# A change to a kernel

A Trainium2 kernel in raw Bass. Each change is traced through the code before it is run; then its result is given, and at the end why.

## The inputs

From the reference program:

~~~python
D_MODEL = 1024
BATCH = 1
SEQ = 1024
DEPTH = 2
DEC_BATCH = 8
DEC_SEQ = 8
PAST_LEN = 512
PAGE_SIZE = 128
N_META = 16
N_EVEN = (DEPTH + 1) // 2
N_ODD = DEPTH // 2
CONV_A_CH = D_MODEL // 2
CONV_A_WIDTH = 31
N_HEADS_B = 8
HEAD_DIM_B = (D_MODEL // 2) // N_HEADS_B
ATT_B_CH = N_HEADS_B * HEAD_DIM_B
Q_BLOCK = 128
FORGET_BIAS_INIT = 3.0
SCONV_CH = D_MODEL // 2
SCONV_WIDTH = 3
POOL_CH = D_MODEL // 2
POOL_WINDOWS = (2, 4, 8, 16)
N_POOL_GROUPS = len(POOL_WINDOWS)
POOL_GROUP_CH = POOL_CH // N_POOL_GROUPS
POOL_HIST = max(POOL_WINDOWS) - 1
D_FF = ((8 * D_MODEL // 3 + 255) // 256) * 256
EVEN_IN = 2 * CONV_A_CH + 3 * ATT_B_CH + N_HEADS_B
EVEN_MIX = CONV_A_CH + ATT_B_CH
ODD_IN = 3 * SCONV_CH + POOL_CH
ODD_MIX = SCONV_CH + POOL_CH
DEEPNORM_ALPHA = float((2 * DEPTH) ** 0.25)
DEEPNORM_BETA = float((8 * DEPTH) ** -0.25)
LN_EPS = 1e-5
kernel_name = "hybrid_conformer_fox_shortconv_pool_step"
~~~

The reference program's inputs, by name, type and shape:

~~~text
x_prompt: float32 [1, 1024, 1024]
x_sample: float32 [8, 8, 1024]
cache_k: float32 [40, 1, 128, 8, 64]
cache_v: float32 [40, 1, 128, 8, 64]
cache_logf: float32 [40, 1, 128, 8]
page_table: int32 [8, 4]
state_conv_a: float32 [8, 1, 30, 512]
state_sconv: float32 [8, 1, 2, 512]
state_pool: float32 [8, 1, 15, 512]
meta_tokens: float32 [16, 1024]
w_in_even: float32 [1, 1024, 2568]
b_forget: float32 [1, 8]
w_dw_a: float32 [1, 31, 512]
b_dw_a: float32 [1, 512]
ln_a_g: float32 [1, 512]
ln_a_b: float32 [1, 512]
w_out_even: float32 [1, 1024, 1024]
w_in_odd: float32 [1, 1024, 2048]
w_sconv: float32 [1, 3, 512]
w_pool_mix: float32 [1, 4, 128, 128]
pool_scale: float32 [1, 512]
w_out_odd: float32 [1, 1024, 1024]
ln_mix_g: float32 [2, 1024]
ln_mix_b: float32 [2, 1024]
w_ffn_gate: float32 [2, 1024, 2816]
w_ffn_up: float32 [2, 1024, 2816]
w_ffn_down: float32 [2, 2816, 1024]
ln_ffn_g: float32 [2, 1024]
ln_ffn_b: float32 [2, 1024]
~~~

## The kernel

This version passes the check below. Parts that the changes do not touch are left out, as marked.

~~~python
from contextlib import ExitStack
import numpy as np
import concourse.bass as bass
from concourse import mybir
F32 = mybir.dt.float32
F32R = mybir.dt.float32r
I32 = mybir.dt.int32
ALU = mybir.AluOpType
ACT = mybir.ActivationFunctionType
AX_X = mybir.AxisListType.X
P = 128
D = 1024
KT = D // P
META, SEQ = 16, 1024
TP = META + SEQ
NS, NQ = 8, 8
T = TP + NS * NQ
NC = 3
C = T // NC
HALF = D // 2
HT = HALF // P
NH, HD = 8, 64
CW, SW, PW = 31, 3, 16
HA, HS, HP = CW - 1, SW - 1, PW - 1
FF = 2816
NG = FF // P // 2
PAGE, NPAGE = 128, 4
PAST = PAGE * NPAGE
KS = PAST + NQ
ALPHA = float(4 ** 0.25)
EPS = 1e-5
NEG = -float(2 ** 100)
NTT = (T + P - 1) // P
EA, ES, EP = HA + TP + NS * (HA + NQ), HS + TP + NS * (HS + NQ), HP + TP + NS * (HP + NQ)
R_DW, R_BDW, R_LAG, R_LAB, R_SC, R_PS = 0, 31, 32, 33, 34, 37
# ... lines 36 to 40 left out
ST_FF1 = ST_OUT1 + 4
ST_END = ST_FF1 + 3 * NG
GU_UG, GU_QKV, GU_FF0 = 0, 12, 30
GU_ODD = GU_FF0 + 6 * NG
GU_FF1 = GU_ODD + 24
DN_OUT0, DN_FF0 = 0, 24
DN_OUT1 = DN_FF0 + 24 * NG
# ... lines 48 to 53 stand in the diff
    k[:, K_ID:K_ID + P] = np.eye(P)
    k[:, K_O1024:K_O1024 + P] = 1.0 / D
    k[:, K_O512:K_O512 + P] = 1.0 / HALF
    i = np.arange(P)
    k[:, K_MASK:K_MASK + P] = np.where(i[None, :] > i[:, None], NEG, 0.0)
    q = np.arange(64) % NQ
    k[:64, K_MS:K_MS + NQ] = np.where(np.arange(NQ)[None, :] > q[:, None], NEG, 0.0)
# ... lines 61 to 72 left out
def build(nc, t):
    ctx = ExitStack()
    with ctx:
        def at(name, off, shape, dt=F32):
            n = int(np.prod(shape[1:])) * 4
            assert off % 32 == 0 and off + n <= 229344, (name, off, n)
            return nc.alloc_sbuf_tensor_at(name, shape, dt, offset=off), (off + n + 31) // 32 * 32
# ... lines 80 to 83 left out
        PTB, o = at("PTB", o, [1, NS * NPAGE], I32)
        BF, o = at("BF", o, [NH, 8])
        assert o <= 21120
# ... lines 87 to 89 left out
        AH, o = at("AH", A0, [P, KT, T], F32R)
        AL, B0 = at("AL", o, [P, KT, T], F32R)
        R0 = B0 + 12 * T * 4
        QKV, _ = at("QKV", B0, [P, 12, T])
        AEXT, o = at("AEXT", R0, [P, HT, EA])
        CACC, _ = at("CACC", o, [P, T])
        STA, o = at("STA", B0 + 11 * T * 4, [HA, HALF])
        STB, _ = at("STB", o, [NS * NQ, HALF])
        S, o = at("S", R0 + 26400, [P, 2, C])
        HF, _ = at("HF", o, [P, 2, C])
        ACMP, _ = at("ACMP", o, [P, HT, NS, NQ])
        SELC, _ = at("SELC", o, [P, NS, NH, NQ])
        WFR, o = at("WFR", R0 + 32288, [P, KT, NH])
        WFH, o = at("WFH", o, [P, KT, NH], F32R)
        WFL, o = at("WFL", o, [P, KT, NH], F32R)
        LFR, o = at("LFR", o, [P, NPAGE, NS, NH])
        HH, o = at("HH", B0, [P, 2, T], F32R)
        HL, o = at("HL", o, [P, 2, T], F32R)
        Y, o = at("Y", o, [P, KT, T])
        SQ, o = at("SQ", R0, [P, KT, C])
# ... lines 110 to 119 stand in the diff
        SIN, o = at("SIN", o, [P, 2, HALF])
        STG, o = at("STG", A0, [P, 4, HALF])
        LFZ, o = at("LFZ", o, [NH, 3, T])
        LFC, o = at("LFC", o, [NH, TP])
        LCH, o = at("LCH", o, [NH, TP], F32R)
        LCL, o = at("LCL", o, [NH, TP], F32R)
        LFO, o = at("LFO", o, [P, NTT, NH])
# ... lines 127 to 131 left out
        assert o >= stage_end
# ... lines 133 to 139 left out
        assert o <= B0
        KR, o = at("KR", A0, [P, 2, NPAGE, HALF])
        VR, o = at("VR", o, [P, 2, NPAGE + 1, HALF])
        KTS, o = at("KTS", o, [P, 2, HT, KS])
        PSA, o = at("PSA", o, [64, 2, KS])
        PTS, o = at("PTS", o, [P, 2, NPAGE + 1, 64])
        QBD, o = at("QBD", o, [P, 2, 328])
        LFS, o = at("LFS", o, [64, KS])
        KBS, o = at("KBS", o, [P, KS])
        SLS, o = at("SLS", o, [P, 2, 64])
        CQ2, o = at("CQ2", o, [P, NQ])
        ST5, o = at("ST5", o, [64, 2, 8])
        assert o <= B0
        MIX, o = at("MIX", B0, [P, HT, ES + T + EP])
        YEXT, BG, PEXT = MIX[:, :, 0:ES], MIX[:, :, ES:ES + T], MIX[:, :, ES + T:]
        assert (ES + T + EP) * 4 <= 4 * T * 4
        T1, o = at("T1", o, [P, EP + 1])
        T2, o = at("T2", o, [P, EP + 1])
        DH, o = at("DH", o, [P, T], F32R)
        WMR, _ = at("WMR", o, [P, HT, P])
        DL, o = at("DL", o, [P, T], F32R)
# ... lines 161 to 163 left out
        assert o <= R0 + 26400
        WMH, o = at("WMH", R0 + 29344, [P, HT, P], F32R)
        WML, o = at("WML", o, [P, HT, P], F32R)
        DF = (T1, T2, T1, T2)
        YO, _ = at("YO", A0, [P, 4, D])
        PS = ctx.enter_context(nc.psum_tensor("PS", [P, 8, 512], F32))
        XT = nc.dram_tensor("x_spill", [P, KT, T], F32, kind="Internal").ap()
        LFD = nc.dram_tensor("lf_spill", [NS * NH, NQ], F32, kind="Internal").ap()
        IDN = CST[:, K_ID:K_ID + P]
        ONES_D, ONES_H = CST[:, K_O1024:K_O1024 + P], CST[:, K_O512:K_O512 + P]
# ... lines 174 to 183 left out
        def row(k, r):
            return PRT[:, k % HT, r + k // HT:r + k // HT + 1]
# ... lines 186 to 195 left out
        acmp_ready, sta_sent, acc_step, acc_done, conv_done = (sem("acmp_ready"), sem("sta_sent"), sem("acc_step"),
                                                              sem("acc_done"), sem("conv_done"))
# ... lines 198 to 213 left out
        sqk_done, snm, sexp, src_, spn = sem("sqk_done"), sem("snm"), sem("sexp"), sem("src_"), sem("spn")
        spt_done, spt_ready, spv_done, satt = sem("spt_done"), sem("spt_ready"), sem("spv_done"), sem("satt")
        la_sum, la_mean, la_cen, la_sq, la_sum2, la_var, la_sd, la_rs, la_nrm, la_act, la_hi = (
            sem("la_sum"), sem("la_mean"), sem("la_cen"), sem("la_sq"), sem("la_sum2"), sem("la_var"), sem("la_sd"),
            sem("la_rs"), sem("la_nrm"), sem("la_act"), sem("la_hi"))
        m_ready, y_in = sem("m_ready"), [sem(f"y_in{i}") for i in range(KT)]
# ... lines 220 to 261 left out
        def chunk(c):
            return slice(c * C, (c + 1) * C)
# ... lines 264 to 271 left out
        def _(sp):
            def load(n, pos, src):
                sp.wait_ge(w_lo, n - 3)
                sp.dma_start(raw_cols(pos) if len(src.shape) == 3 else RAW[:, pos, :], src).then_inc(w_loaded[pos], 16)
# ... lines 276 to 278 left out
            for i in range(NTT):
                if i >= 3:
                    sp.wait_ge(t_done, 2 * (i - 2))
                for r, n, name, first in token_pieces(i):
                    sp.dma_start(XIN[r:r + n, i % 3, :], xsrc[name][first:first + n, :]).then_inc(s_xin[i % 3], 16)
# ... lines 284 to 316 left out
            def pages(s, j, wait):
# ... lines 318 to 321 left out
                for g, r in enumerate(rows):
                    sp.dma_start(KR[:, j, g, :], t["cache_k"][bass.ds(r, 1)].rearrange("a e p h d -> (a e p) (h d)")).then_inc(kr_in[j], 16)
                if wait:
                    sp.wait_ge(spv_done, s)
                for g, r in enumerate(rows):
                    sp.dma_start(VR[:, j, g, :], t["cache_v"][bass.ds(r, 1)].rearrange("a e p h d -> (a e p) (h d)")).then_inc(vr_in[j], 16)
                sp.dma_start(VR[0:NQ, j, NPAGE, :], vs[bass.ds(s, 1)].rearrange("s q n -> (s q) n")).then_inc(vr_in[j], 16)
# ... lines 329 to 333 left out
            def residual(layer):
                sp.wait_ge(m_ready, 12 * (layer + 1))
# ... lines 336 to 365 left out
        def _(gp):
# ... lines 367 to 378 left out
            gp.memset(AEXT[:, :, 0:HA], 0.0).then_inc(ext_zero, 1)
# ... lines 380 to 385 left out
            with gp.Fori(0, NS) as s:
                for g in range(NPAGE):
                    r = gp.value_load(PTB[0:1, bass.ds(s * NPAGE + g, 1)], min_val=0, max_val=t["cache_logf"].shape[0] - 1)
                    gp.dma_start(LFR[:, g, bass.ds(s, 1), :].rearrange("p a h -> p (a h)"),
                                 t["cache_logf"][bass.ds(r, 1)].rearrange("a e p h -> (a e p) h")).then_inc(lfr_in, 16)
            gp.wait_ge(gu_free, 2 + GU_QKV)
            for k in range(HT):
                gp.tensor_copy(ACMP[:, k, :, :], sample_cols(AEXT, HA, k)).then_inc(acmp_ready, 1)
# ... lines 394 to 398 left out
            for k in range(HT):
                gp.wait_ge(acc_done, k + 1)
                gp.tensor_copy(AEXT[:, k, 0:T], CACC[:]).then_inc(conv_done, 1)
# ... lines 402 to 405 left out
            gp.dma_start(LFD.rearrange("(s h) q -> h s q", s=NS), by_seq(LFZ[:, 2, TP:T])).then_inc(lfd_sent, 16)
            gp.wait_ge(conv_done, HT)
# ... lines 408 to 422 left out
            gp.sem_inc(ab_open, 1)
            with gp.Fori(0, 2) as it:
                for a, h2, j, i, m, n, _, _ in ATT:
                    gp.wait_ge(rc_ready, 36 * it + a + 1)
                    gp.nop(nofuse=True)
                    gp.tensor_scalar(PB[0:m, a % 3, 0:n], PB[0:m, a % 3, 0:n], ST4[0:m, 2, a:a + 1], 1.0,
                                     ALU.mult, ALU.mult).then_inc(pn_ready, 1)
            gp.wait_ge(att_evac, 1 + 72)
            gp.dma_start(SELC[:].rearrange("p s h q -> p (s h q)"), t["consts"][:, K_SEL:K_ALL]).then_inc(sel_in, 16)
            gp.dma_start(LFS[:, PAST:KS], LFD).then_inc(lfs_in, 16)
            gp.memset(QBD[:], 0.0).then_inc(qbd_zero, 1)
            gp.wait_ge(qbd_zero, 1)
# ... lines 435 to 458 stand in the diff
                ins.then_inc(ln_part, 1)
                gp.wait_ge(ln_part, parts[0])
            def mean_sums(ln, c):
                cc, k = chunk(c), 3 * ln + c
                gp.wait_ge(d_free, LN_DONE[ln][c])
                if k:
                    gp.wait_ge(ln_mean, k)
                partial(gp.tensor_tensor(YSM[:], Y[:, 0:2, cc], Y[:, 2:4, cc], ALU.add))
                partial(gp.tensor_tensor(YSM[:], YSM[:], Y[:, 4:6, cc], ALU.add))
                gp.tensor_tensor(YSM[:], YSM[:], Y[:, 6:8, cc], ALU.add).then_inc(ln_sum, 1)
            def square_sums(ln, c):
# ... lines 470 to 473 left out
                partial(gp.tensor_tensor(YSV[:], SQ[:, 0:2, :], SQ[:, 2:4, :], ALU.add))
                gp.wait_ge(ln_sq, 4 * k + 4)
                partial(gp.tensor_tensor(YSV[:], YSV[:], SQ[:, 4:6, :], ALU.add))
                gp.tensor_tensor(YSV[:], YSV[:], SQ[:, 6:8, :], ALU.add).then_inc(ln_sum2, 1)
            def spill(c):
                gp.wait_ge(ln_xf, 4 * (3 + c) + 4)
                gp.dma_start(XT[:, :, chunk(c)], Y[:, :, chunk(c)]).then_inc(xt_spill, 16)
# ... lines 481 to 511 left out
                    dst = t["y_prompt"][0, a - META:a - META + w, :] if a < TP else t["y_sample"].rearrange("s q d -> (s q) d")
                    gp.dma_start(dst, YO[0:w, n % 4, :]).then_inc(yo_sent[n % 4], 16)
                    n += 1
            layer_norm(3, store_y)
            for i in range(4):
                gp.wait_ge(yo_sent[i], 16 * len(range(i, sum(map(len, YPIECES)), 4)))
            gp.wait_ge(sta_sent, 16 * (1 + NS))
        @block.tensor
# ... lines 520 to 525 stand in the diff
                return pe.matmul(out, wl, xh, start=False, stop=last)
            def transposes(u, bank, pieces):
                pe.wait_ge(t_free, u + 1)
                for out, src, idn in pieces:
                    m = pe.transpose(out, src, idn)
                m.then_inc(t_done, 1)
            def gu_stage(stage, pos, unit, par, before=None):
                pe.wait_ge(w_lo, 2 * stage + 2)
                for c in range(NC):
                    if before:
                        before(c)
                    pe.wait_ge(gu_free, unit + c + 1)
                    for w in range(2):
                        out = PS[:, 2 * ((par + c) % 2) + w, 0:C]
                        for k in range(KT):
                            ks = slice(k * P, (k + 1) * P)
# ... lines 542 to 551 stand in the diff
                    pe.wait_ge(ln_sd, k)
                norm_product(ONES_D, YSM, ln_sum, ln_mean, k)
            def variance(ln, c):
                norm_product(ONES_D, YSV, ln_sum2, ln_var, 3 * ln + c)
            def gu_unit(pos, unit, par, c):
                pe.wait_ge(gu_free, unit + 1)
                for w in range(2):
                    for k in range(KT):
                        ks = slice(k * P, (k + 1) * P)
                        m = mm3(PS[:, 2 * par + w, 0:C], WHI[:, pos + w, ks], WLO[:, pos + w, ks], AH[:, k, chunk(c)], AL[:, k, chunk(c)],
                                k == 0, k == KT - 1)
                m.then_inc(gu_done, 1)
            def gu_stage(stage, pos, unit, par, before=None):
                pe.wait_ge(w_lo, 2 * stage + 2)
                for c in range(NC):
# ... lines 567 to 569 left out
            def head(ln, st, unit):
                variance(ln, 0)
                mean(ln, 1)
                for c in range(NC):
# ... lines 574 to 597 left out
            with pe.Fori(0, 2) as it:
# ... lines 599 to 619 left out
            pe.wait_ge(f_act, NC)
# ... lines 621 to 631 left out
            def scores(it, a, h2, j, i, m, n, na, nb):
# ... lines 633 to 639 left out
                for b in range((n + 511) // 512):
# ... lines 641 to 647 left out
                    mm = pe.matmul(out, QS2[:, h2, ms], KS2[:, h2, lo:hi], start=False, stop=True)
                mm.then_inc(qk_done, 1)
            def turn(it, a, h2, j, i, m, n, na, nb):
                pe.wait_ge(pn_ready, 36 * it + a + 1)
                for g in range((i + 4) // 4):
# ... lines 653 to 658 left out
                    for jt in range(4 * g, min(4 * g + 4, i + 1)):
                        kw = min(P, TP - jt * P)
                        mm = pe.transpose(PS[0:kw, 5 + g % 2, (jt - 4 * g) * P:(jt - 4 * g) * P + m], PB[0:m, a % 3, jt * P:jt * P + kw],
                                          IDN[0:m, 0:m])
                    mm.then_inc(tb_done if g == 1 else ta_done, 1)
            def values(it, a, h2, j, i, m, n, na, nb):
# ... lines 665 to 670 left out
                for jt in range(i + 1):
                    kw = min(P, TP - jt * P)
                    mm = pe.matmul(PS[0:HD, 7, 0:m], VP[0:kw, j, jt, HD * h2:HD * (h2 + 1)], PT[0:kw, a % 2, jt, 0:m],
                                   start=(jt == 0), stop=(jt == i))
                mm.then_inc(pv_done, 1)
            with pe.Fori(0, 2) as it:
# ... lines 677 to 684 left out
            pe.wait_ge(lfr_in, 16 * NS * NPAGE)
            u = TU_LFS
            transposes(u, 6, [(PS[0:64, 6, g * P:(g + 1) * P], LFR[:, g, :, :].rearrange("p s h -> p (s h)"), IDN) for g in range(NPAGE)])
            pe.wait_ge(t_free, 4 + TU_LFS + 1)
            pe.wait_ge(qbd_zero, 2)
            def turn_keys(s, j, loads):
                pe.wait_ge(kr_in[j], 64 * loads)
                for c in range(HT):
                    pe.wait_ge(kt_ready, 4 * s + c + 1)
                    for g in range(NPAGE):
                        mm = pe.transpose(PS[:, c, g * P:(g + 1) * P], KR[:, j, g, c * P:(c + 1) * P], IDN)
                    mm.then_inc(sk_done, 1)
            def sample_scores(s, j):
# ... lines 698 to 701 left out
                pe.wait_ge(sexp, s + 1)
                for b, lo, hi in ((4, 0, PAST), (5, PAST, KS)):
                    out = PS[0:64, b, 0:hi - lo]
                    for c in range(HT):
                        pe.matmul(out, QBD[:, j, 64 * c:64 * c + 64], KTS[:, j, c, lo:hi], start=(c == 0), stop=False)
                    mm = pe.matmul(out, SLS[:, j, :], KBS[:, lo:hi], start=False, stop=(b == 4))
                mm = pe.matmul(PS[0:64, 5, 0:NQ], IDN[0:64, 0:64], CST[0:64, K_MS:K_MS + NQ], start=False, stop=True)
                mm.then_inc(sqk_done, 1)
            def sample_values(s, j, loads):
                pe.wait_ge(spn, s + 1)
                pe.wait_ge(spt_ready, s + 1)
                pe.nop(nofuse=True)
                for g in range(NPAGE + 1):
                    kw = P if g < NPAGE else NQ
                    mm = pe.transpose(PS[0:kw, 6, 64 * g:64 * g + 64], PSA[:, j, g * P:g * P + kw], IDN[0:64, 0:64])
                mm.then_inc(spt_done, 1)
                pe.wait_ge(spt_ready, s + 2)
                pe.wait_ge(vr_in[j], 80 * loads)
                pe.wait_ge(satt, s + 1)
                for c in range(HT):
                    for g in range(NPAGE + 1):
                        kw = P if g < NPAGE else NQ
                        mm = pe.matmul(PS[:, 7, 16 * c:16 * c + 16], VR[0:kw, j, g, c * P:(c + 1) * P], PTS[0:kw, j, g, 16 * c:16 * c + 16],
                                       start=(g == 0), stop=(g == NPAGE))
# ... lines 726 to 746 stand in the diff
                    pe.wait_ge(w_lo, 2 * (st + q) + 2)
                    for c in range(NC):
                        pe.wait_ge(m_ready, 12 * layer + 4 * (c + 1))
                        if q == 3 and c == 2:
                            mean(2 * layer, 0)
                        for w in range(2):
                            n = 6 * q + 2 * c + w
                            pe.wait_ge(d_free, dn + n + 1)
                            for k in range(KT):
                                ks = slice(k * P, (k + 1) * P)
                                m = mm3(PS[:, 4 + n % 3, 0:C], WHI[:, pos + w, ks], WLO[:, pos + w, ks], AH[:, k, chunk(c)],
                                        AL[:, k, chunk(c)], k == 0, k == KT - 1)
                            m.then_inc(d_done, 1)
            def ffn(f):
# ... lines 761 to 763 left out
                def down(g, par, last=False):
                    pos = 2 * (st + 3 * par + 2) % 4
                    pe.wait_ge(w_lo, 2 * (st + 3 * g) + 6)
                    for c in range(NC):
# ... lines 768 to 770 left out
                        for o in range(KT):
                            n = 8 * c + o
                            pe.wait_ge(d_free, dn + 24 * g + n + 1)
                            for w in range(2):
                                os = slice(o * P, (o + 1) * P)
                                m = mm3(PS[:, 4 + n % 3, 0:C], WHI[:, pos + w, os], WLO[:, pos + w, os], HH[:, w, chunk(c)], HL[:, w, chunk(c)],
# ... lines 777 to 784 left out
                with pe.Fori(0, NG // 2 - 1) as it:
# ... lines 786 to 791 left out
            def mix(i):
# ... lines 793 to 800 left out
                for c in range(NC):
                    pe.wait_ge(mix_evac, 3 * i + c + 1)
                    mm3(PS[:, 4 + c, 0:C], WMH[:, i, :], WML[:, i, :], DH[:, chunk(c)], DL[:, chunk(c)], True, True).then_inc(mix_done, 1)
# ... lines 804 to 843 left out
        def _(act):
            act.sem_inc(exp_done, 2)
            act.sem_inc(ptb_ready, 1)
            act.sem_inc(att_evac, 1)
            act.sem_inc(kt_ready, 4)
            act.sem_inc(sexp, 1)
            act.sem_inc(spt_ready, 1)
            act.sem_inc(satt, 1)
            act.sem_inc(mix_evac, 3)
            def split(stage, pos, it2=None):
                for j in range(2):
                    n = 2 * stage + j
                    act.wait_ge(w_loaded[pos + j], 16 * it2 if it2 is not None else 16 * (n // 4 + 1))
                    act.copy(WHI[:, pos + j, :], RAW[:, pos + j, :]).then_inc(w_hi, 1)
            def loads(stage_base, it):
                return stage_base // 2 + it + 1
            def x_tile(i):
                for h in range(2):
                    u = 2 * i + h
                    act.wait_ge(t_done, u + 1)
                    src = PS[:, 4 + u % 4, :].rearrange("p (k n) -> p k n", k=4)[:, :, 0:tw[i]]
                    act.copy(AH[:, 4 * h:4 * h + 4, i * P:i * P + tw[i]], src).then_inc(x_hi, 1)
                    if i >= 2:
                        act.wait_ge(xt_sent[i % 2], 16 * (i // 2))
                    act.copy(XTT[:, i % 2, 4 * h:4 * h + 4, 0:tw[i]], src).then_inc(xt_copy, 1)
# ... lines 869 to 873 left out
            def gated(unit, par, func, s_tile, bank0_to=None):
                act.wait_ge(gu_done, unit + 1)
                act.activation(s_tile[:, par, :] if bank0_to is None else bank0_to, PS[:, 2 * par, 0:C], func).then_inc(s_ready, 1)
# ... lines 877 to 882 left out
            act.copy(WFH[:], WFR[:]).then_inc(wf_hi, 1)
# ... lines 884 to 892 left out
            act.wait_ge(f_done, NC)
            act.wait_ge(s_bf, 16)
            for c in range(NC):
                act.activation(LFZ[:, 0, chunk(c)], PS[0:NH, 4 + c, 0:C], ACT.Identity, bias=BF[:, 0:1]).then_inc(f_act, 1)
            act.wait_ge(f_act, NC)
            act.activation(LFZ[:, 1, :], LFZ[:, 0, :], ACT.Abs).then_inc(f_act, 1)
            act.wait_ge(f_act, NC + 1)
            act.activation(LFZ[:, 1, :], LFZ[:, 1, :], ACT.Exp, scale=-1.0).then_inc(f_act, 1)
            act.wait_ge(f_act, NC + 2)
            act.activation(LFZ[:, 1, :], LFZ[:, 1, :], ACT.Ln, bias=1.0).then_inc(f_act, 1)
            act.wait_ge(c_ready, 1)
            act.copy(LCH[:], LFC[:]).then_inc(c_hi, 1)
            act.wait_ge(ab_open, 1)
            act.copy(IDR[:], IDN).then_inc(idr_ready, 1)
            act.copy(MKR[:], CST[:, K_MASK:K_MASK + P]).then_inc(idr_ready, 1)
            def expo(it, a, h2, j, i, m, n, na, nb):
                base = (0, 3)[a % 2]
                act.wait_ge(nm_ready, 36 * it + a + 1)
                src = PS[0:m, base:base + (n + 511) // 512, :].rearrange("p b n -> p (b n)")[:, 0:n]
                act.activation(PB[0:m, a % 3, 0:n], src, ACT.Exp, bias=ST4[0:m, 0, a:a + 1],
                               accum_out=ST4[0:m, 1, a:a + 1]).then_inc(exp_done, 1)
            def turned(it, a, h2, j, i, m, n, na, nb):
                if i > 3:
                    act.wait_ge(tb_done, NB * it + nb + 1)
                    w = min(i + 1, 8) - 4
                    act.copy(PT[:, a % 2, 4:4 + w, 0:m], PS[:, 6, :].rearrange("p (k n) -> p k n", k=4)[:, 0:w, 0:m]).then_inc(ptb_ready, 1)
            def result(it, a, h2, j, i, m, n, na, nb):
                act.wait_ge(pv_done, 36 * it + a + 2)
                act.nop(nofuse=True)
                act.activation(QKV[HD * h2:HD * (h2 + 1), bass.ds(2 * it + j, 1), i * P:i * P + m].rearrange("p a n -> p (a n)"),
                               PS[0:HD, 7, 0:m], ACT.Copy).then_inc(att_evac, 1)
            def head_high(it, x, part):
                h2 = x % 2
                if x >= 2 and part == 0:
                    act.wait_ge(qk_done, 36 * it + 9 * (x - 1))
                    act.nop(nofuse=True)
                own, other = slice(HD * h2, HD * (h2 + 1)), slice(HD * (1 - h2), HD * (2 - h2))
                tile, out, scale = ((HT, KS1[own, h2, :], 1.0), (0, QS1[own, h2, :], HD ** -0.5), (HT, KS1[other, h2, :], 1.0),
                                    (0, QS2[0:HD, h2, :], HD ** -0.5))[part]
                src = QKV[own, bass.ds(2 * it + x // 2 + tile, 1), 0:TP].rearrange("p a n -> p (a n)")
                act.activation(out, src, ACT.Copy, scale=scale).then_inc(qk_hi, 1)
            with act.Fori(0, 2) as it:
                act.wait_ge(pv_done, 1 + 36 * it)
                act.nop(nofuse=True)
# ... lines 937 to 948 left out
            act.copy(CQ2[64:128, :], KBS[0:64, PAST:KS]).then_inc(cq_ready, 1)
            act.wait_ge(qbd_zero, 1)
            def queries(s, j):
                act.nop(nofuse=True)
                for h2 in range(2):
                    dst = QBD[HD * h2:HD * (h2 + 1), j, 8 * h2:8 * h2 + 320].rearrange("p (c x) -> p c x", x=80)[:, :, 0:NQ]
                    act.mul(dst, QKV[HD * h2:HD * (h2 + 1), 0:HT, bass.ds(TP + s * NQ, NQ)], HD ** -0.5).then_inc(qbd_ready, 1)
            def keys(s, j, cs):
                for c in cs:
                    act.wait_ge(sk_done, 4 * s + c + 1)
                    act.copy(KTS[:, j, c, 0:PAST], PS[:, c, :]).then_inc(kt_ready, 1)
            def sample_exp(s, j):
                act.wait_ge(snm, s + 1)
                act.activation(PSA[:, j, :], PS[0:64, 4:6, :].rearrange("p b n -> p (b n)")[:, 0:KS], ACT.Exp,
                               bias=ST5[:, j, 0:1], accum_out=ST5[:, j, 1:2]).then_inc(sexp, 1)
            def sample_result(s, j):
                act.wait_ge(spt_done, s + 1)
                act.copy(PTS[:, j, 0:NPAGE, :], PS[:, 6, 0:256].rearrange("p (g n) -> p g n", g=NPAGE))
                act.copy(PTS[0:NQ, j, NPAGE, :], PS[0:NQ, 6, 256:320]).then_inc(spt_ready, 1)
                act.wait_ge(spv_done, s + 2)
                act.nop(nofuse=True)
                for h2 in range(2):
                    src = PS[HD * h2:HD * (h2 + 1), 7, 0:64].rearrange("p (c x) -> p c x", x=16)[:, :, 8 * h2:8 * h2 + NQ]
                    mm = act.activation(QKV[HD * h2:HD * (h2 + 1), 0:HT, bass.ds(TP + s * NQ, NQ)], src, ACT.Copy)
                mm.then_inc(satt, 1)
            def sequence(s, j):
                queries(s + 1, 1 - j)
                keys(s + 1, 1 - j, (0, 1))
                sample_exp(s, j)
                keys(s + 1, 1 - j, (2, 3))
# ... lines 979 to 1008 stand in the diff
                    act.wait_ge(ln_sum2, k)
                for q in range(4):
                    act.wait_ge(ln_cen, 4 * k + q + 1)
                    act.activation(SQ[:, 2 * q:2 * q + 2, :], Y[:, 2 * q:2 * q + 2, chunk(c)], ACT.Square).then_inc(ln_sq, 1)
            def deviation(ln, c):
                k = 3 * ln + c
                act.wait_ge(ln_var, k + 1)
                act.activation(RSD[:, c % 2, :], PS[:, 7, 0:C], ACT.Sqrt, bias=EPS).then_inc(ln_sd, 1)
            def finish(ln, c):
                k, layer, cc = 3 * ln + c, ln // 2, chunk(c)
                g, b = ((R_MG, R_MB), (R_FG, R_FB))[ln % 2]
                for q in range(5):
                    if q < 4:
                        act.wait_ge(ln_nrm, 4 * k + q + 1)
                        for o in (2 * q, 2 * q + 1):
                            last = act.activation(Y[:, o, cc], Y[:, o, cc], ACT.Identity, bias=row(o, b + 2 * layer), scale=row(o, g + 2 * layer))
                        last.then_inc(ln_xf, 1)
                    if q and ln < 3:
                        act.wait_ge(ln_xf, 4 * k + q)
                        act.copy(AH[:, 2 * q - 2:2 * q, cc], Y[:, 2 * q - 2:2 * q, cc]).then_inc(ln_hi, 1)
            def head(ln, split_next, unit, split_after):
# ... lines 1030 to 1034 left out
                for c in range(NC):
# ... lines 1036 to 1049 left out
            def hidden(g, f, gu, j, c, u=None):
                u = 3 * j + c if u is None else u
                v, par = 66 * f + 6 * g + u, u % 2
                gated(gu + 6 * g + u, par, ACT.Silu, S)
                act.wait_ge(gu_free, 2 + gu + 6 * g + u + 1)
                act.copy(HH[:, j, chunk(c)], HF[:, par, :]).then_inc(hh_ready, 1)
            def ffn(f):
# ... lines 1057 to 1062 left out
                def group(it, par, last=False):
                    g = 2 * it + (1 if par else 2)
                    for j in range(3):
# ... lines 1066 to 1068 left out
                        for e in range(0 if last and j == 2 else 2):
                            act.wait_ge(w_loaded[2 * s1 % 4 + e], 16 * (s1 // 2 + 1) + 48 * it)
                            act.copy(WHI[:, 2 * s1 % 4 + e, :], RAW[:, 2 * s1 % 4 + e, :]).then_inc(w_hi, 1)
# ... lines 1072 to 1079 left out
            def mixed(i):
                for c in range(NC):
                    act.wait_ge(mix_done, 3 * i + c + 1)
                    act.activation(YEXT[:, i, chunk(c)], PS[:, 4 + c, 0:C], ACT.Identity, scale=row(i, R_PS)).then_inc(mix_evac, 1)
# ... lines 1084 to 1095 left out
            for i in range(HT):
# ... lines 1097 to 1100 left out
                if i == 0:
                    act.wait_ge(wm_in, 16)
                    act.copy(WMH[:], WMR[:]).then_inc(wm_hi, 1)
# ... lines 1104 to 1106 left out
                act.copy(DH[:], DF[i][:, 0:T]).then_inc(dh_ready, 1)
# ... lines 1108 to 1113 left out
            for c in range(NC):
                for q in range(4):
                    src = BG if q < 2 else YEXT
                    act.copy(AH[:, 2 * q:2 * q + 2, chunk(c)], src[:, 2 * q % 4:2 * q % 4 + 2, chunk(c)]).then_inc(la_hi, 1)
# ... lines 1118 to 1129 left out
        def _(dve):
            dve.sem_inc(t_free, 4)
            dve.sem_inc(gu_free, 2)
            dve.sem_inc(d_free, 3)
            dve.sem_inc(pta_ready, 1)
            dve.sem_inc(ot_free, 1)
            def f32(ap):
                return ap.bitcast(F32)
            def two(ap):
                return ap.unsqueeze(1).to_broadcast([P, 2, C])
            def low(out, x, hi):
                return dve.tensor_tensor(out, x, f32(hi), ALU.subtract)
            def split_slot(n, pos, j):
                dve.wait_ge(w_hi, n + j + 1)
                low(WLO[:, pos + j, :], RAW[:, pos + j, :], WHI[:, pos + j, :]).then_inc(w_lo, 1)
# ... lines 1145 to 1149 left out
            def x_tile(i):
                for h in range(2):
                    u, cols = 2 * i + h, slice(i * P, i * P + tw[i])
                    dve.wait_ge(xt_copy, u + 1)
                    src = PS[:, 4 + u % 4, :].rearrange("p (k n) -> p k n", k=4)[:, :, 0:tw[i]]
                    low(AL[:, 4 * h:4 * h + 4, cols], src, AH[:, 4 * h:4 * h + 4, cols]).then_inc(t_free, 1)
# ... lines 1156 to 1163 left out
            for i in range(2):
                u = TU_SA + i
                dve.wait_ge(t_done, u + 1)
                for k in range(HT):
                    src = PS[:, 4 + u % 4, 4 * HA * k:4 * HA * (k + 1)].rearrange("p (s e) -> p s e", s=4)
# ... lines 1169 to 1186 left out
            def taps():
                steps = 0
                for k in range(HT):
                    dve.wait_ge(ext_zero, 1)
                    dve.wait_ge(gu_free, 2 + 3 * (k + 1))
                    if k:
                        dve.wait_ge(conv_done, k)
                    for j in range(CW):
# ... lines 1195 to 1198 left out
                        if j == 0:
                            for acc, src in ((acc_p, in_p), (acc_s, in_s)):
                                dve.tensor_scalar(acc, src, row(k, R_DW), row(k, R_BDW), ALU.mult, ALU.add).then_inc(acc_step, 1)
                            steps += 2
                        elif j < CW - 1:
                            for acc, src in ((acc_p, in_p), (acc_s, in_s)):
                                dve.scalar_tensor_tensor(acc, src, row(k, R_DW + j), acc, ALU.mult, ALU.add).then_inc(acc_step, 1)
                            steps += 2
                        else:
                            dve.scalar_tensor_tensor(acc_p, in_p, row(k, R_DW + j), acc_p, ALU.mult, ALU.add)
                            dve.scalar_tensor_tensor(acc_s, in_s, row(k, R_DW + j), acc_s, ALU.mult, ALU.add).then_inc(acc_done, 1)
                        yield
            conv = taps()
            for k in range(HT):
                split_stage(k + 1)
                for c in range(NC):
                    n = 3 * k + c
                    dve.wait_ge(s_ready, n + 1)
                    to_ext(AEXT, HA, k, c, product(n % 2, S)).then_inc(gu_free, 1)
# ... lines 1218 to 1220 left out
            low(WFL[:], WFR[:], WFH[:]).then_inc(wf_lo, 1)
# ... lines 1222 to 1224 left out
            for q in range(6):
# ... lines 1226 to 1228 left out
                for c in range(NC):
                    n = 3 * q + c
                    dve.wait_ge(s_ready, GU_QKV + n + 1)
                    dve.tensor_copy(QKV[:, 2 * q + 1, chunk(c)], PS[:, 2 * (n % 2) + 1, 0:C]).then_inc(gu_free, 1)
# ... lines 1233 to 1236 left out
            dve.wait_ge(f_act, NC + 3)
            dve.scalar_tensor_tensor(LFZ[:, 2, :], LFZ[:, 0, :], 0.0, LFZ[:, 1, :], ALU.min, ALU.subtract).then_inc(lf_ready, 1)
            dve.wait_ge(lf_ready, 1)
            dve.tensor_tensor_scan(LFC[:], CST[0:NH, K_ONE:K_ONE + 1].to_broadcast([NH, TP]), LFZ[:, 2, 0:TP], 0.0,
                                   ALU.mult, ALU.add).then_inc(c_ready, 1)
            dve.wait_ge(c_hi, 1)
            low(LCL[:], LFC[:], LCH[:]).then_inc(c_lo, 1)
# ... lines 1244 to 1254 left out
            def peak(it, a, h2, j, i, m, n, na, nb):
                base = (0, 3)[a % 2]
                dve.wait_ge(qk_done, 36 * it + a + 1)
                src = PS[0:m, base:base + (n + 511) // 512, :].rearrange("p b n -> p (b n)")[:, 0:n]
                dve.tensor_reduce(ST4[0:m, 0, a:a + 1], src, AX_X, ALU.max, negate=True).then_inc(nm_ready, 1)
            def inverse(it, a, h2, j, i, m, n, na, nb):
                dve.wait_ge(exp_done, 36 * it + a + 3)
                dve.reciprocal(ST4[0:m, 2, a:a + 1], ST4[0:m, 1, a:a + 1]).then_inc(rc_ready, 1)
            def turned(it, a, h2, j, i, m, n, na, nb):
# ... lines 1264 to 1271 left out
            def head_low(it, x, part):
                h2 = x % 2
                own, other = slice(HD * h2, HD * (h2 + 1)), slice(HD * (1 - h2), HD * (2 - h2))
                if part == 0:
                    dve.wait_ge(qk_hi, 16 * it + 4 * x + 1)
                    src = QKV[own, bass.ds(2 * it + x // 2 + HT, 1), 0:TP].rearrange("p a n -> p (a n)")
                    low(KS2[0:HD, h2, :], src, KS1[own, h2, :]).then_inc(qk_lo, 1)
                elif part == 1:
                    dve.wait_ge(qk_hi, 16 * it + 4 * x + 2)
                    src = QKV[own, bass.ds(2 * it + x // 2, 1), 0:TP].rearrange("p a n -> p (a n)")
                    dve.scalar_tensor_tensor(QS1[other, h2, :], src, HD ** -0.5, f32(QS1[own, h2, :]), ALU.mult, ALU.subtract).then_inc(qk_lo, 1)
                else:
                    dve.tensor_scalar(QS2[64:96, h2, :], QBA[:], CST[0:32, bass.ds(K_MSK + 4 * it + x, 1)], None, ALU.mult).then_inc(qk_lo, 1)
            with dve.Fori(0, 2) as it:
# ... lines 1286 to 1296 left out
            dve.wait_ge(t_done, TU_LFS + 1)
            dve.tensor_copy(LFS[:, 0:PAST], PS[0:64, 6, :]).then_inc(t_free, 1)
            dve.wait_ge(t_free, 4 + TU_LFS + 1)
            dve.wait_ge(lfs_in, 16)
            dve.tensor_tensor_scan(KBS[0:64, :], CST[0:64, K_ONE:K_ONE + 1].to_broadcast([64, KS]), LFS[:], 0.0,
                                   ALU.mult, ALU.add).then_inc(cs_ready, 1)
            dve.wait_ge(sel_in, 16)
# ... lines 1304 to 1339 stand in the diff
                    ts = slice(2 * q, 2 * q + 2)
                    dve.wait_ge(ln_mean, k + 1)
                    dve.tensor_tensor(Y[:, ts, cc], Y[:, ts, cc], two(PS[:, 7, 0:C]), ALU.subtract).then_inc(ln_cen, 1)
            def normalise(ln, c):
                k, cc, rs = 3 * ln + c, chunk(c), RSD[:, c % 2, :]
                dve.wait_ge(ln_sd, k + 1)
                dve.reciprocal(rs, rs).then_inc(ln_rs, 1)
                dve.wait_ge(ln_rs, k + 1)
                for q in range(4):
                    ts = slice(2 * q, 2 * q + 2)
                    dve.wait_ge(ln_sq, 4 * k + q + 1)
                    dve.tensor_tensor(Y[:, ts, cc], Y[:, ts, cc], two(rs), ALU.mult).then_inc(ln_nrm, 1)
            def x_low(ln, c):
                k, cc = 3 * ln + c, chunk(c)
                for q in range(4):
                    ts = slice(2 * q, 2 * q + 2)
                    dve.wait_ge(ln_hi, 4 * k + q + 1)
                    low(AL[:, ts, cc], Y[:, ts, cc], AH[:, ts, cc]).then_inc(x_ready, 1)
            def head(ln, split_next, unit, split_after):
# ... lines 1359 to 1362 left out
                for c in range(NC):
# ... lines 1364 to 1372 left out
            def out_product(layer, st, dn):
                for q in range(4):
                    split_stage(st + q + 1)
                    for c in range(NC):
                        for w in range(2):
# ... lines 1378 to 1383 left out
                            y = Y[:, o, chunk(c)]
                            dve.scalar_tensor_tensor(y, y, ALPHA, PS[:, 4 + n % 3, 0:C], ALU.mult, ALU.add).then_inc(d_free, 1)
            def hidden(g, f, gu, j, c, u=None):
# ... lines 1387 to 1389 left out
                dve.tensor_tensor(HF[:, par, :], S[:, par, :], PS[:, 2 * par + 1, 0:C], ALU.mult).then_inc(gu_free, 1)
                dve.wait_ge(hh_ready, v + 1)
                low(HL[:, j, chunk(c)], HF[:, par, :], HH[:, j, chunk(c)]).then_inc(h_ready, 1)
            def down(g, f, dn, split_slot, first=False, last=False):
                for c in range(NC):
                    for o in range(KT):
# ... lines 1396 to 1400 left out
                        if first:
                            dve.scalar_tensor_tensor(y, y, ALPHA, PS[:, 4 + n % 3, 0:C], ALU.mult, ALU.add).then_inc(d_free, 1)
                        else:
                            dve.tensor_tensor(y, y, PS[:, 4 + n % 3, 0:C], ALU.add).then_inc(d_free, 1)
# ... lines 1405 to 1451 left out
            for i in range(HT):
# ... lines 1453 to 1456 left out
                if i == 0:
                    dve.wait_ge(wm_hi, 1)
                    low(WML[:], WMR[:], WMH[:]).then_inc(wm_lo, 1)
# ... lines 1460 to 1476 left out
                dve.tensor_tensor(BG[:, i, :], BG[:, i, :], T1[:, 0:T], ALU.mult).then_inc(oc_done, 1)
                src, lo = PEXT[:, i, :], 0
                for d in range(i + 1):
                    w, dst = 1 << d, (T2, T1)[d % 2]
                    step(dve.tensor_tensor(dst[:, lo + w:EP], src[:, lo + w:EP], src[:, lo:EP - w], ALU.add))
                    src, lo = dst, lo + w
                w, df = 2 << i, DF[i]
                first = src[:, HP:HP + PW]
# ... lines 1485 to 1488 left out
                dve.scalar_tensor_tensor(by_seq(df[:, TP:T]), sums, 1.0 / w, p_new, ALU.mult, ALU.subtract).then_inc(df_ready, 1)
# ... lines 1490 to 1492 left out
                low(DL[:], df[:, 0:T], DH[:]).then_inc(dl_ready, 1)
            new_rows(HT - 1)
            for c in range(NC):
                for q in range(4):
                    src = BG if q < 2 else YEXT
                    dve.wait_ge(la_hi, 12 + 4 * c + q + 1)
                    qs = slice(2 * q, 2 * q + 2)
# ... lines 1500 to 1543 left out
~~~

## The check

Each version is built for the chip and then run in the instruction-level simulator with its race detector on. The run must end, and the outputs must be finite and agree with the reference within bounds. A version can fail by a data race, a semaphore race, a deadlock, NaN or inf, wrong values, a read of memory that it has not written, or a refusal by the build. The simulator fills memory that was never written with NaN and refuses most reads of bytes that still belong to an earlier tile.

## Change 1, to the kernel above

~~~diff
--- before.py
+++ after.py
@@ -48,6 +48,7 @@
 DN_FF1 = DN_OUT1 + 24
 TU_X, TU_PAR, TU_SA, TU_A, TU_KV, TU_LF, TU_LFS, TU_ST, TU_Y = 0, 18, 19, 21, 23, 41, 42, 43, 45
 TAPS = 6
+LA = 512 - C
 ORDER = (tuple(range(9)), (0, 8, 1, 2, 3, 4, 5, 6, 7))
 def constants():
     k = np.zeros((P, K_ALL), np.float32)
@@ -110,10 +111,11 @@
         RSD, o = at("RSD", o, [P, 2, C])
         YSM, o = at("YSM", o, [P, 2, C])
         YSV, o = at("YSV", o, [P, 2, C])
-        YCA, o = at("YCA", B0 + 4 * T * 4, [P, HT, C])
+        YCA, o = at("YCA", B0 + 8 * T * 4, [P, HT, C])
         SQA, o = at("SQA", o, [P, HT, C])
         YSA, o = at("YSA", o, [P, 2, C])
         RSA, o = at("RSA", o, [P, C])
+        assert o <= R0
         XIN, o = at("XIN", B0, [P, 3, D])
         XTT, o = at("XTT", o, [P, 2, KT, P])
         PIN, o = at("PIN", o, [R_ALL, HALF])
@@ -435,24 +437,24 @@
             gp.memset(KBS[64:128, :], 1.0).then_inc(qbd_zero, 1)
             gp.wait_ge(qbd_zero, 2)
             gp.wait_ge(sel_ready, 1)
+            gp.wait_ge(conv_done, HT)
+            assert NC == NS // 2 - 1
             def new_keys(s, j):
                 gp.tensor_copy(SLS[:, j, :], SELC[:, bass.ds(s, 1), :, :].rearrange("p a h q -> p (a h q)")).then_inc(sls_ready, 1)
                 gp.tensor_copy(KTS[:, j, :, PAST:KS], QKV[:, HT:2 * HT, bass.ds(TP + s * NQ, NQ)]).then_inc(kt_new, 1)
             for j in range(2):
                 new_keys(j, j)
-            with gp.Fori(0, NS // 2 - 1) as it:
-                for j in range(2):
-                    gp.wait_ge(sqk_done, 2 * it + j + 1)
-                    new_keys(2 * it + 2 + j, j)
-            gp.wait_ge(satt, 1 + NS)
-            gp.wait_ge(conv_done, HT)
-            for c in range(NC):
-                if c:
-                    gp.wait_ge(la_var, c)
-                gp.tensor_tensor(YSA[:], AEXT[:, 0:2, chunk(c)], AEXT[:, 2:4, chunk(c)], ALU.add).then_inc(la_sum, 1)
-                gp.wait_ge(la_mean, c + 1)
-                gp.wait_ge(la_sq, 2 * (c + 1))
+            with gp.Fori(0, NC) as it:
+                cc = bass.ds(it * C, C)
+                gp.wait_ge(la_var, it + 1)
+                gp.tensor_tensor(YSA[:], AEXT[:, 0:2, cc], AEXT[:, 2:4, cc], ALU.add).then_inc(la_sum, 1)
+                gp.wait_ge(sqk_done, 2 * it + 1)
+                new_keys(2 * it + 2, 0)
+                gp.wait_ge(la_mean, it + 1)
+                gp.wait_ge(la_sq, 2 * it + 2)
                 gp.tensor_tensor(YSA[:], SQA[:, 0:2, :], SQA[:, 2:4, :], ALU.add).then_inc(la_sum2, 1)
+                gp.wait_ge(sqk_done, 2 * it + 2)
+                new_keys(2 * it + 3, 1)
             parts = [0]
             def partial(ins):
                 parts[0] += 1
@@ -520,6 +522,7 @@
         def _(pe):
             pe.sem_inc(pv_done, 1)
             pe.sem_inc(spv_done, 1)
+            pe.sem_inc(la_var, 1)
             def mm3(out, wh, wl, xh, xl, first, last):
                 pe.matmul(out, wh, xh, start=first, stop=False)
                 pe.matmul(out, wh, xl, start=False, stop=False)
@@ -542,10 +545,10 @@
                             m = mm3(out, WHI[:, pos + w, ks], WLO[:, pos + w, ks], AH[:, k, chunk(c)], AL[:, k, chunk(c)],
                                     k == 0, k == KT - 1)
                     m.then_inc(gu_done, 1)
-            def norm_product(ones, ys, s_in, s_res, k):
+            def norm_product(ones, ys, s_in, s_res, k, first=0):
                 pe.wait_ge(s_in, k + 1)
-                pe.matmul(PS[:, 7, 0:C], ones, ys[:, 0, :], start=True, stop=False)
-                pe.matmul(PS[:, 7, 0:C], ones, ys[:, 1, :], start=False, stop=True).then_inc(s_res, 1)
+                pe.matmul(PS[:, 7, first:first + C], ones, ys[:, 0, :], start=True, stop=False)
+                pe.matmul(PS[:, 7, first:first + C], ones, ys[:, 1, :], start=False, stop=True).then_inc(s_res, 1)
             def mean(ln, c):
                 k = 3 * ln + c
                 if k:
@@ -726,21 +729,16 @@
                 mm.then_inc(spv_done, 1)
             turn_keys(0, 0, 1)
             sample_scores(0, 0)
-            def sequence(s, j, it):
+            def sequence(s, j, it, beside=lambda: None):
                 turn_keys(s + 1, 1 - j, it + 1 + j)
                 sample_values(s, j, it + 1)
+                beside()
                 sample_scores(s + 1, 1 - j)
-            with pe.Fori(0, NS // 2 - 1) as it:
-                for j in range(2):
-                    sequence(2 * it + j, j, it)
+            with pe.Fori(0, NC) as it:
+                sequence(2 * it, 0, it, lambda: norm_product(ONES_H, YSA, la_sum, la_mean, it, LA))
+                sequence(2 * it + 1, 1, it, lambda: norm_product(ONES_H, YSA, la_sum2, la_var, it, LA))
             sequence(NS - 2, 0, NS // 2 - 1)
             sample_values(NS - 1, 1, NS // 2)
-            pe.wait_ge(satt, 1 + NS)
-            for c in range(NC):
-                if c:
-                    pe.wait_ge(la_sd, c)
-                norm_product(ONES_H, YSA, la_sum, la_mean, c)
-                norm_product(ONES_H, YSA, la_sum2, la_var, c)
             def out_product(layer, st, dn):
                 for q in range(4):
                     pos = 2 * (st + q) % 4
@@ -979,30 +977,28 @@
                 sample_result(s, j)
             queries(0, 0)
             keys(0, 0, range(HT))
-            with act.Fori(0, NS // 2 - 1) as it:
-                for j in range(2):
-                    sequence(2 * it + j, j)
+            with act.Fori(0, NC) as it:
+                cc = bass.ds(it * C, C)
+                sequence(2 * it, 0)
+                for q in range(2):
+                    act.wait_ge(la_cen, 2 * it + q + 1)
+                    act.activation(SQA[:, 2 * q:2 * q + 2, :], YCA[:, 2 * q:2 * q + 2, :], ACT.Square).then_inc(la_sq, 1)
+                sequence(2 * it + 1, 1)
+                act.wait_ge(la_var, it + 2)
+                act.activation(RSA[:], PS[:, 7, LA:LA + C], ACT.Sqrt, bias=EPS).then_inc(la_sd, 1)
+                act.wait_ge(la_nrm, 2 * it + 2)
+                act.nop(nofuse=True)
+                for k in range(HT):
+                    act.activation(AEXT[:, k, cc], YCA[:, k, :], ACT.Silu, bias=row(k, R_LAB), scale=row(k, R_LAG)).then_inc(la_act, 1)
             sequence(NS - 2, 0)
             sample_exp(NS - 1, 1)
             sample_result(NS - 1, 1)
+            act.wait_ge(satt, 1 + NS)
+            act.wait_ge(la_act, HT * NC)
             for c in range(NC):
-                if c:
-                    act.wait_ge(m_ready, 4 * c)
-                for q in range(2):
-                    act.wait_ge(la_cen, 2 * c + q + 1)
-                    act.activation(SQA[:, 2 * q:2 * q + 2, :], YCA[:, 2 * q:2 * q + 2, :], ACT.Square).then_inc(la_sq, 1)
-                act.wait_ge(la_var, c + 1)
-                act.activation(RSA[:], PS[:, 7, 0:C], ACT.Sqrt, bias=EPS).then_inc(la_sd, 1)
-                if c == 0:
-                    act.wait_ge(satt, 1 + NS)
-                for q in range(2):
-                    act.copy(AH[:, HT + 2 * q:HT + 2 * q + 2, chunk(c)], QKV[:, 2 * q:2 * q + 2, chunk(c)]).then_inc(la_hi, 1)
-                for k in range(HT):
-                    act.wait_ge(la_nrm, 2 * c + k // 2 + 1)
-                    act.activation(SQA[:, k, :], YCA[:, k, :], ACT.Silu, bias=row(k, R_LAB), scale=row(k, R_LAG)).then_inc(la_act, 1)
-                for q in range(2):
-                    act.wait_ge(la_act, 4 * c + 2 * q + 2)
-                    act.copy(AH[:, 2 * q:2 * q + 2, chunk(c)], SQA[:, 2 * q:2 * q + 2, :]).then_inc(la_hi, 1)
+                for q in range(4):
+                    src = AEXT if q < 2 else QKV
+                    act.copy(AH[:, 2 * q:2 * q + 2, chunk(c)], src[:, 2 * q % 4:2 * q % 4 + 2, chunk(c)]).then_inc(la_hi, 1)
             def squares(ln, c):
                 k = 3 * ln + c
                 if k:
@@ -1304,36 +1300,34 @@
             dve.wait_ge(cq_ready, 1)
             half = SELC[64:128].rearrange("p s h q -> p (s h) q")
             dve.tensor_tensor(half, half, CQ2[64:128, :].unsqueeze(1).to_broadcast([64, NS * NH, NQ]), ALU.mult).then_inc(sel_ready, 1)
-            with dve.Fori(0, NS // 2) as it:
-                for j in range(2):
-                    s = 2 * it + j
-                    dve.wait_ge(sqk_done, s + 1)
-                    dve.tensor_reduce(ST5[:, j, 0:1], PS[0:64, 4:6, :].rearrange("p b n -> p (b n)")[:, 0:KS], AX_X, ALU.max,
-                                      negate=True).then_inc(snm, 1)
-                    dve.wait_ge(sexp, s + 2)
-                    dve.reciprocal(ST5[:, j, 2:3], ST5[:, j, 1:2]).then_inc(src_, 1)
-                    dve.wait_ge(src_, s + 1)
-                    dve.tensor_scalar(PSA[:, j, :], PSA[:, j, :], ST5[:, j, 2:3], None, ALU.mult).then_inc(spn, 1)
-            for c in range(NC):
-                cc = chunk(c)
-                dve.wait_ge(la_mean, c + 1)
+            def softmax(s, j):
+                dve.wait_ge(sqk_done, s + 1)
+                dve.tensor_reduce(ST5[:, j, 0:1], PS[0:64, 4:6, :].rearrange("p b n -> p (b n)")[:, 0:KS], AX_X, ALU.max,
+                                  negate=True).then_inc(snm, 1)
+                dve.wait_ge(sexp, s + 2)
+                dve.reciprocal(ST5[:, j, 2:3], ST5[:, j, 1:2]).then_inc(src_, 1)
+                dve.wait_ge(src_, s + 1)
+                dve.tensor_scalar(PSA[:, j, :], PSA[:, j, :], ST5[:, j, 2:3], None, ALU.mult).then_inc(spn, 1)
+            with dve.Fori(0, NC) as it:
+                softmax(2 * it, 0)
+                dve.wait_ge(la_mean, it + 1)
                 for q in range(2):
                     qs = slice(2 * q, 2 * q + 2)
-                    dve.tensor_tensor(YCA[:, qs, :], AEXT[:, qs, cc], two(PS[:, 7, 0:C]), ALU.subtract).then_inc(la_cen, 1)
-                dve.wait_ge(la_sd, c + 1)
+                    dve.tensor_tensor(YCA[:, qs, :], AEXT[:, qs, bass.ds(it * C, C)], two(PS[:, 7, LA:LA + C]), ALU.subtract).then_inc(la_cen, 1)
+                softmax(2 * it + 1, 1)
+                dve.wait_ge(la_sd, it + 1)
                 dve.reciprocal(RSA[:], RSA[:]).then_inc(la_rs, 1)
-                dve.wait_ge(la_rs, c + 1)
+                dve.wait_ge(la_rs, it + 1)
                 for q in range(2):
                     qs = slice(2 * q, 2 * q + 2)
                     dve.tensor_tensor(YCA[:, qs, :], YCA[:, qs, :], two(RSA[:]), ALU.mult).then_inc(la_nrm, 1)
-                for q in range(2):
-                    qs, ks = slice(2 * q, 2 * q + 2), slice(HT + 2 * q, HT + 2 * q + 2)
+            softmax(NS - 2, 0)
+            softmax(NS - 1, 1)
+            for c in range(NC):
+                for q in range(4):
+                    src, qs = AEXT if q < 2 else QKV, slice(2 * q, 2 * q + 2)
                     dve.wait_ge(la_hi, 4 * c + q + 1)
-                    low(AL[:, ks, cc], QKV[:, qs, cc], AH[:, ks, cc]).then_inc(m_ready, 1)
-                for q in range(2):
-                    qs = slice(2 * q, 2 * q + 2)
-                    dve.wait_ge(la_hi, 4 * c + 2 + q + 1)
-                    low(AL[:, qs, cc], SQA[:, qs, :], AH[:, qs, cc]).then_inc(m_ready, 1)
+                    low(AL[:, qs, chunk(c)], src[:, 2 * q % 4:2 * q % 4 + 2, chunk(c)], AH[:, qs, chunk(c)]).then_inc(m_ready, 1)
             def centre(ln, c, qs=range(4)):
                 k, cc = 3 * ln + c, chunk(c)
                 for q in qs:
~~~

### Trace

**Step 1, the hunks in order.**
- Constant: `LA = 512 - C`. T = 1040 + 64 = 1104, C = 368, LA = 144.
- Layout: YCA, SQA, YSA and RSA move from B0+4·T·4 to B0+8·T·4, with a new assert against R0.
- Pool: the `conv_done` wait moves up. LayerNorm sums and `new_keys` share three trips, and the post-loop `satt` wait goes.
- PE: `la_var` is seeded with 1, and `norm_product` gains a column offset in bank 7. Mean and variance products go between `sample_values` and `sample_scores`. The later block, with its `satt` and `la_sd` waits, goes.
- ACT: squares, Sqrt and Silu move into the loop. Silu writes AEXT, and the final copies read AEXT and QKV.
- DVE: `softmax` is factored out. Centring and scaling move into the loop, and final lows read AEXT and QKV.

**Step 2, space.** From B0, YCA starts at 35328 and takes 4·368·4 = 5888, to 41216. SQA ends at 47104, YSA at 50048 and RSA at 51520. R0 − B0 = 12·1104·4 = 52992, so the assert holds. These bytes are QKV rows 8 to 11. The sample loop reads rows 0:4 and 4:8, which end at 35328, and new values arrive from `vs` in DRAM. STA starts at 48576 and overlaps YSA and RSA. It also overlaps QKV row 11 in the passing layout; its writer and send are left out, so no fault is claimed there.

**Step 3, operands and offset.** Columns 144:512 of bank 7 stay within one bank. `chunk(c)` becomes `bass.ds(it * C, C)`, with starts 0, 368 and 736 and end 1104, below EA = 1374. Pool touches only SBUF. Each DVE centring instruction has one PSUM tensor input. Silu writes fp32 AEXT in SBUF. The operands are legal.

**Step 4, can the loops stop?** On trip 0, Pool's `la_var >= 1` meets the PE seed and publishes `la_sum` 1. `sqk_done >= 1` comes from the initial `sample_scores(0, 0)`. PE runs `sample_values(0)`, then the mean. DVE centres before `softmax(1, 1)`; ACT finishes `sequence(0, 0)` and squares to `la_sq` 2. Pool publishes `la_sum2` 1. PE has meanwhile issued scores 1, and after values 1 it forms the variance and raises `la_var` to 2. ACT's `it + 2` is met and Sqrt raises `la_sd`. DVE leaves `softmax(1)`, scales, and raises `la_nrm` to 2. Scores 2 need Pool's `new_keys(2, 0)`, issued before Pool waits for the mean. Trip 1 repeats with samples 2 and 3. Trip 2 uses 4 and 5, prepares keys 6 and 7, and ends with `la_var` 4 and `la_act` 12. The tail handles 6 and 7. No cycle appears in the printed waits.

**Step 5, are the LayerNorm buffers reused too early?** YSA's variance sum waits for `la_mean`; the next mean sum waits for the preceding variance through `la_var`. SQA is safe because PE's next mean follows the variance that waited for `la_sum2`. YCA needs more: DVE's trip-1 centring has no `la_act` wait. It waits for `la_mean` 2, however, and PE forms that after `sample_values(2)`, which waits `spt_ready >= 4`. ACT raises that after trip 0's Silu in its strict FIFO, where earlier reads belong to earlier instructions. Silu itself waits `la_nrm >= 2*it + 2`, so both halves of YCA are ready. RSA follows the same chain. AEXT chunks are disjoint between Silu and Pool's next sum.

**Step 6, bank 7 between PE and DVE.** Can `sample_values(1)` write columns 0:64 while DVE reads the mean at 144:512? PE first waits `spn >= 2`. DVE signals that from `softmax(1, 1)`, queued after both centring instructions. On trips 1 and 2 the thresholds are 4 and 6. That pair is ordered. For Sqrt against `sample_values(2*it+2)`, PE needs an `spt_ready` that ACT raises after Sqrt, so that pair is ordered too.

**Step 7, bank 7 between PE and ACT.** Attention output is `PS[:, 7, 16 * c:16 * c + 16]`, signalled by `spv_done`. ACT waits `spv_done >= s + 2` and reads `PS[HD * h2:HD * (h2 + 1), 7, 0:64]`; only its last read raises `satt`. Right after the values, PE calls `beside()`, whose sole wait is `pe.wait_ge(s_in, k + 1)`, before it writes `PS[:, 7, first:first + C]`.

For s = 0, k = 0: `la_sum` 1 depends on the PE seed and `conv_done`, not on ACT's result. After `spv_done` 2, ACT may read bank 7 columns 0:64 on partitions 0 to 127 while PE writes columns 144:512 on those partitions. `satt >= 1` inside `sample_values(0)` was met by the seed and does not cover this read. PE asks for `satt >= 2` only in the next `sample_values`.

For s = 1, the variance waits `la_sum2 >= 1`. That chain passes through `la_sq` 2, issued by ACT before `sequence(1, 1)`, so result 1 is again unordered. The middle trip has s = 2 and 3. For s = 2, `la_sum` 2 follows `la_var` 2, not `satt` 4. On the last trip, s = 5 has `la_sum2` 3 against `satt` 7, also unrelated. Six unordered pairs exist.

**Step 8, do disjoint columns close it?** The bytes differ, and clearing written bits leaves old data in place. The Trainium skill's PSUM page nevertheless describes bank collisions for a TensorE write and a ScalarE read on the same bank and quadrant, including at disjoint columns, and asks for ordering by bank and quadrant. All four quadrants are shared here. The removed `satt` wait had ordered the old norm block after attention results. The new offset avoids overwriting but supplies no order.

**Step 9, remaining final copies.** ACT waits `satt >= 9` and `la_act >= 12` before overwriting the A0 region. `satt` 9 implies that PE consumed the last sample's tiles. DVE lows wait for each `la_hi`. Their 12 `m_ready` increments match PE's `4 * (c + 1)` thresholds. Source indices give rows 0:2 and 2:4 twice, first AEXT and then QKV, in the same order as before.

**Step 10, forecast.** No deadlock or value fault surfaced. The first expected fault is a bank 7 conflict at sample 0: ACT's result read against PE's mean product, with no wait between them. PE is normally ready to issue as ACT is released. The remaining doubt is whether the detector treats disjoint columns of one bank as a conflict.

Verdict before the run: it fails with a data race (chance of passing: 29 in 100).

### Result

The version failed with a data race.

~~~text
PsumBankConflict: PSUM bank conflict (core 0): Activation READ(PS) and the earlier PE WRITE(PS) both use PSUM bank 7, partitions 0-31, and nothing orders them: the earlier instruction is PE instruction #2791 and engine Activation is only synchronized with PE instructions through #2789.
Prior Instruction I-3736 :  PE Matmult out=[dt.float32@PS_set+3728:[[4096, 128], [1, 368]]] in=[dt.float32@YSA_80_set+368:[[736, 128], [1, 368]], dt.float32@CST_49_set+256:[[600, 128], [1, 128]]] start_tensor_calc=False stop_tensor_calc=True tile_size=(128, 128) tile_position=(0, 0)  update:S[la_mean]++1
Current Instruction I-12625 : ACT Activation out=[dt.float32@QKV_58_set:R[Activation_tmp_12623][[13248, 64], [1104, 4], [1, 8]]] in=[dt.float32@PS_set+3584:[[4096, 64], [16, 4], [1, 8]], 0, 1, 0] func=ActivationFunctionType.Copy 
~~~

## Trying a fix

Step 7 found this fault. Matmult #2791, raising `la_mean`, is the second mean product at PS column offset 3728 (3584 + 144); I-12625 is the result read at 3584. PE needs `satt >= s + 2` before `beside()`, covering mean and variance products alike.

~~~diff
--- before.py
+++ after.py
@@ -733,4 +733,5 @@
                 turn_keys(s + 1, 1 - j, it + 1 + j)
                 sample_values(s, j, it + 1)
+                pe.wait_ge(satt, s + 2)
                 beside()
                 sample_scores(s + 1, 1 - j)
~~~

`satt` starts at 1 and the last read of result s makes it s + 2, so all six products follow their result. That result needs keys s + 1, which `turn_keys` has already turned, and values s, already issued, so no cycle should form. DVE's centring also falls after that read. Remaining risk lies in left-out users of the bytes now under YSA and RSA, and in faults the first one hid. Chance of passing: 80 in 100.

The patched version passed the check.

The run confirms that `satt >= s + 2` before `beside()` orders the result reads against the six products and forms no deadlock; the patched version was not run on a chip. It cures the fault. It gives up the overlap of result s with the products and with scores s + 1. The call `sequence(NS - 2, 0, NS // 2 - 1)` gets the wait without needing it; placing it inside the two lambdas would spare that call. The risk named for left-out lines did not show. Matmult #2791 is the second matmul of a mean product, the one that reads `ys[:, 1, :]`; the message does not say which trip it belongs to.

## Why change 1 failed

The rule is the one on the Trainium skill's PSUM page: two engines' accesses to one bank and quadrant need an order between them, even at disjoint columns. In the passing kernel `pe.wait_ge(satt, 1 + NS)` before the norm products gave it. The page measured collisions on trn2 for a TensorE write against a ScalarE read, so a chip would be exposed whenever the two overlap.

The trace in hindsight. The forecast was right. Steps 7 and 8 decided it and hold: the first followed `spv_done` to ACT's read and found only `s_in` before the write in `beside()`, the second supplied the bank rule. The recounted values hold: LA = 144, YCA at 35328, RSA end 51520, R0 − B0 = 52992, `satt` 4 after sample 2 and 7 after sample 5, and six samples exposed (0 to 5). One phrase in step 9 is loose: "in the same order as before" holds for the rows of AH, but before the change ACT and DVE handled the QKV half of each chunk first. Step 10's "PE is normally ready to issue" is a guess about timing. Step 2 left STA open because its writer is left out; the patched version keeps that layout and passed. The failing run settles the doubt in step 10: the checker does treat disjoint columns of one bank as a conflict. It stopped at one pair, so the other five were not shown to fail one by one. Step 7 counts only PE against ACT. For samples 0, 2 and 4, DVE's centring reads of bank 7, released by `la_mean`, were also unordered against ACT's result read, and the page counts reads against reads; the added wait orders these too.

To carry over. When a matmul is moved beside another engine's access to the same PSUM bank and quadrant, look for a semaphore chain from the completion of one to the start of the other, in either direction; choosing other columns of the bank supplies no order.
